# A change to a kernel

A Trainium2 kernel in raw Bass. Each change is traced through the code before it is run; then its result is given, and at the end why.

## The inputs

From the reference program:

~~~python
D_MODEL = 1024
BATCH = 1
SEQ = 256
DEPTH = 1
HEAD_DIM = D_MODEL // 16
GLA_HEADS = 4
GLA_DK = HEAD_DIM // 2
GLA_DV = HEAD_DIM
GLA_GATE_RANK = 16
GLA_GATE_TAU = 16.0
GLA_CHUNK = 64
CONV_CH = 4 * HEAD_DIM
CONV_GROUPS = 4
CONV_WIDTH = 31
DIFF_HEADS = 4
DIFF_D = HEAD_DIM
Q_BLOCK = 128
D_MIX = GLA_HEADS * GLA_DV + CONV_CH + DIFF_HEADS * 2 * DIFF_D
IN_SPLITS = (GLA_HEADS * GLA_DK, GLA_HEADS * GLA_DK, GLA_HEADS * GLA_DV, GLA_GATE_RANK,
             GLA_HEADS * GLA_DV, 2 * CONV_CH, DIFF_HEADS * 2 * DIFF_D,
             DIFF_HEADS * 2 * DIFF_D, DIFF_HEADS * 2 * DIFF_D)
N_IN = sum(IN_SPLITS)
N_GROUPS = 4
EXPERTS_PER_GROUP = 4
N_EXPERTS = N_GROUPS * EXPERTS_PER_GROUP
TOP_K = 2
D_EXPERT = D_MODEL // 4
EPS = 1e-6
DEPTH_2 = 2
HEAD_DIM_2 = D_MODEL // 16
NSA_HEADS = 8
NSA_KV_GROUPS = 2
FOX_HEADS = 4
MOBA_HEADS = 4
MIX_WIDTH = (NSA_HEADS + FOX_HEADS + MOBA_HEADS) * HEAD_DIM_2
ROPE_DIM = HEAD_DIM_2 // 4
ROPE_THETA = 500000.0
CMP_LEN = 32
def setup_inputs(seed=0):
    out = dict(first_inputs(seed))
    for name, value in second_inputs(seed + 1).items():
        if name != "x":
            out[name + "_2"] = value
    return out
def setup_inputs(seed=0):
    import zlib
    import numpy as np
    out = dict(_drawn_inputs(seed))
    spreads = {}
    factors = {'gla_norm_g': 5.258,
     'conv_norm_g': 5.446,
     'conv_norm_b': 8.0,
     'diff_qnorm_g': 2.752,
     'diff_knorm_g': 2.942,
     'diff_lq2': 8.0,
     'diff_subln_g': 2.906,
     'router_group_b': 6.696,
     'router_expert_b': 7.85,
     'norm_g_2': 3.64,
     'b_ada_2': 6.119,
     'fox_fbias_2': 64.0,
     'cmp_pos_2': 7.072}
    for name, (base, spread) in spreads.items():
        noise = np.random.default_rng([zlib.crc32(name.encode()), seed]).standard_normal(out[name].shape)
        drawn = base * np.exp(spread * noise) if base else spread * noise
        out[name] = __import__('jax').numpy.asarray(drawn.astype(out[name].dtype))
    for name, factor in factors.items():
        out[name] = (out[name] * factor).astype(out[name].dtype)
    return out
~~~

## The kernel

This version passes the check below. Parts that the changes do not touch are left out, as marked.

~~~python
import numpy as np
import concourse.bass as bass
from contextlib import ExitStack
from concourse import mybir
ALU = mybir.AluOpType
ACT = mybir.ActivationFunctionType
F32 = mybir.dt.float32
F32R = mybir.dt.float32r
I32 = mybir.dt.int32
X = mybir.AxisListType.X
D = 1024
EPS = 1e-6
UW = 2048
NRAW = 4
NADA = 2
NSPL = 4
# ... lines 17 to 19 left out
M0, MOE = "m0", "moe"
# ... lines 21 to 25 left out
def offsets(table):
    at, out = 0, {}
# ... lines 28 to 31 left out
COFF, NCOL = offsets(COLS)
ROFF, NROW = offsets(ROWS)
CSOFF, NCST = offsets(CONSTS)
class Signal:
    def __init__(self, sem, known):
        self.sem, self.known, self.n, self.at = sem, known, 0, {}
    def done(self, *key):
        self.n += 1
        self.at[key] = self.n
        return self.sem, 1
# ... lines 42 to 63 left out
def unit_order():
# ... lines 65 to 74 left out
    def ffn(l, i):
# ... lines 76 to 88 left out
ORDER = unit_order()
UNIT = {o[:3]: n for n, o in enumerate(ORDER)}
NU = len(ORDER)
STAGES = [M0, MOE] + [s for l in range(2) for s in (("f", l, 0), ("m", l), ("f", l, 1))] + ["end"]
BEFORE = dict(zip(STAGES[1:], STAGES[:-1]))
AFTER = dict(zip(STAGES[:-1], STAGES[1:]))
SCAN_LEVELS = [128, 64, 32, 16, 8, 4, 2, 1]
class Kernel:
# ... lines 97 to 102 left out
    def memory(self, ctx):
# ... lines 104 to 106 left out
        def over(name, shape):
            at = (nc.sbuf_base + 31) // 32 * 32
# ... lines 109 to 111 left out
        self.ps = ctx.enter_context(nc.psum_tensor("ps", [128, 8, 512], F32))[:, :, :]
        self.raw = sb("raw", [128, NRAW, UW])[:, :, :]
        self.whi = sb("whi", [128, NSPL, UW], F32R)[:, :, :]
        self.wlo = sb("wlo", [128, NSPL, UW], F32R)[:, :, :]
# ... lines 116 to 118 left out
        self.hhi = hr[:, 0:2048].rearrange("p (a b) -> p a b", b=256)
        self.hlo = hr[:, 2048:4096].rearrange("p (a b) -> p a b", b=256)
        self.xn = hreg[:, 4096:6144].rearrange("p (a b) -> p a b", a=2)
        self.xnT = hreg[:, 4096:6144].rearrange("p (a b) -> p a b", b=256)
        self.fing = hreg[:, 0:1024]
        ireg, ir = over("ireg", [128, 11264])
        self.ireg = ireg[:, :]
        self.hidhi = ir[:, 0:5632].rearrange("p (a b) -> p a b", b=256)
        self.hidlo = ir[:, 5632:11264].rearrange("p (a b) -> p a b", b=256)
        self.pj1 = ireg[:, 0:5664].rearrange("p (a b) -> p a b", a=2)
        self.pj2 = ireg[:, 0:5688].rearrange("p (a b) -> p a b", a=2)
        self.gateb = ireg[:, 0:4096].rearrange("p (a b) -> p a b", b=256)
        self.selr = ir[0:16, 4096:6144].rearrange("p (a b) -> p a b", b=128)
        self.gth = ir[0:16, 10720:11232].rearrange("p (a b) -> p a b", a=2)
        self.mhid = ir[:, 4096:6144].rearrange("p (a b c d) -> p a b c d", a=2, b=2, c=2)
        at = self.att_at = 5696
        self.apb = ireg[:, at + 1536:at + 3072].rearrange("p (a b c) -> p a b c", a=2, b=2)
        self.apt = ireg[:, at + 3072:at + 4608].rearrange("p (a b c) -> p a b c", a=2, b=2)
        self.frt_at = at + 4608
        areg = ir[:, at + 2048:at + 3968]
        self.ahi = areg[:, 0:960].rearrange("p (a b c) -> p a b c", a=2, b=16)
# ... lines 140 to 142 left out
        self.hT = self.mixf.rearrange("p (a b) -> p a b", b=256)
        self.sil = self.mixf[:, 0:1024].rearrange("p (a b) -> p a b", b=256)
        self.prd = self.mixf[:, 1024:2048].rearrange("p (a b) -> p a b", b=256)
# ... lines 146 to 150 left out
        self.w2 = greg[:, 1024:1792]
# ... lines 152 to 162 left out
        self.st = sb("st", [128, 72])[:, :]
# ... lines 164 to 178 left out
        self.ident, self.ones, self.mask = const("ident"), const("ones"), const("mask")
# ... lines 180 to 186 left out
        self.P = Signal(sem("pe_result"), known[0])
        self.A = Signal(sem("act_result"), known[1])
        self.V = Signal(sem("dve_result"), known[2])
# ... lines 190 to 225 left out
    def load(self, sp, n):
        width, slot = ORDER[n][3], n % NRAW
# ... lines 228 to 238 left out
    def split_act(self, act, n):
        width, m = ORDER[n][3], n % NSPL
# ... lines 241 to 244 left out
    def split_dve(self, dve, n):
        width, m = ORDER[n][3], n % NSPL
# ... lines 247 to 251 left out
    def ahead_act(self, act, n):
        for k in self.splits_at(n):
            self.split_act(act, k)
    def ahead_dve(self, dve, n):
        for k in self.splits_at(n):
            self.split_dve(dve, k)
    def mark(self, who, unit=None):
        if unit is None:
            return self.plan[who].fill(1)
        return self.plan[who].upto(unit - LAG if who in ("pe", "dve") else unit)
    def fill_sp(self, sp, unit=None):
# ... lines 263 to 266 left out
    def fill_pool(self, pool, unit=None):
        P, G = self.P, self.G
        step = self.step(pool, G)
        for n in self.mark("pool", unit):
            half, u = n % 2, n // 2
# ... lines 272 to 289 left out
    def sums_pe(self, pe, keep, free=None):
        us = self.plan["pe"].close(keep)
        for i, u in enumerate(us):
            if i == 0:
                self.sums_free(pe)
                if free is not None:
                    pe.wait_ge(*self.V(*free))
            self.summed = u
            pe.wait_ge(*self.G("ada", 2 * u + 1))
            for k in range(2):
                c = 256 + 2 * i + k
                mm = pe.matmul(self.ps[:, 7, c:c + 1], self.acc[:, u % NACC, 128 * k:128 * k + 128], self.ones[:, 0:1],
                               start=True, stop=True)
            mm.then_inc(*self.P.done("adasum", u))
    def sums_dve(self, dve, keep, behind=None):
        us = self.plan["dve"].close(keep)
        if us:
            c, n = 2 * us[0], 2 * len(us)
            dve.wait_ge(*self.P(*(behind or ("adasum", us[-1]))))
            dve.tensor_tensor(self.mod2[:, c:c + n], self.ps[:, 7, 256:256 + n], self.col("bada")[:, c:c + n], ALU.add)\
                .then_inc(*self.V.done("mod", us[-1]))
            for u in us[:-1]:
                self.V.at["mod", u] = self.V.n
# ... lines 313 to 330 left out
    def square_act(self, act, st, t):
        for c in range(2):
            if st == M0:
                act.wait_ge(self.s_x[t], 16)
            else:
                act.wait_ge(*self.V("x", BEFORE[st], t, c))
            cols = slice(512 * c, 512 * c + 512)
            act.activation(self.xn[:, t, cols], self.x[:, t, cols], ACT.Square, accum_out=self.st[:, 4 + 2 * t + c:5 + 2 * t + c])\
                .then_inc(*self.A.done("sq", st, t, c))
# ... lines 340 to 359 left out
    def norm_pe(self, pe, st, t):
        pe.wait_ge(*self.V("dg", st, t))
        if t == 0:
            self.sums_free(pe)
        for kp in range(4):
            for k in range(2):
                kt = 2 * kp + k
                mm = pe.matmul(self.ps[:, 4 * (1 - t) + kp, 128 * k:128 * k + 128], self.x[:, t, kt * 128:kt * 128 + 128],
                               self.dgt[:, t, :], start=True, stop=True)
            mm.then_inc(*self.P.done("T", st, t, kp))
    def halves(self, kp, t):
        return slice(2 * kp, 2 * kp + 2), slice(128 * t, 128 * t + 128)
    def turned_act(self, act, st, t):
        P, A, V = self.P, self.A, self.V
        g, shift = self.gains(st)
        for kp in range(4):
            c, tk = self.halves(kp, t)
            if kp % 2:
# ... lines 378 to 383 left out
                for k in range(2):
                    kt = 2 * kp + k
# ... lines 386 to 388 left out
                act.wait_ge(*A("hT", st, t, kp))
            else:
                act.wait_ge(*V("hT", st, t, kp))
            act.activation(self.hhi[:, c, tk], self.hT[:, c, tk], ACT.Copy).then_inc(*A.done("hhi", st, t, kp))
    def turned_dve(self, dve, st, t):
        P, A, V = self.P, self.A, self.V
        g, shift = self.gains(st)
        for kp in range(4):
            c, tk = self.halves(kp, t)
            if kp % 2 == 0:
# ... lines 399 to 401 left out
                for k in range(2):
                    kt = 2 * kp + k
                    src = self.ps[:, 4 * (1 - t) + kp, 128 * k:128 * k + 128]
                    if shift is None:
                        ins = dve.tensor_scalar(self.hT[:, kt, tk], src, g[:, kt:kt + 1], None, ALU.mult)
                    else:
                        ins = dve.tensor_scalar(self.hT[:, kt, tk], src, g[:, kt:kt + 1], shift[:, kt:kt + 1], ALU.mult, ALU.add)
                ins.then_inc(*V.done("hT", st, t, kp))
            dve.wait_ge(*A("hhi", st, t, kp))
            dve.tensor_tensor(self.hlo[:, c, tk], self.hT[:, c, tk], self.hhi[:, c, tk].bitcast(F32), ALU.subtract)\
                .then_inc(*V.done("hlo", st, t, kp))
    def split_pe(self, pe, st, t, kt):
# ... lines 414 to 420 stand in the diff
            kt = 4 * half + i
            wh = self.whi[:, m, i * width:i * width + width]
# ... lines 423 to 428 stand in the diff
            pe.matmul(bank, self.hlo[:, kt, tk], wh, start=False, stop=False)
            if t == 0 and i == 0:
                pe.wait_ge(*self.V("lo", n))
            mm = pe.matmul(bank, self.hhi[:, kt, tk], wl, start=False, stop=kt == 7)
        return mm
    @staticmethod
    def proj_bank(c, t):
        return 4 + t if c == 0 else (2 * (c // 512) + t) % 4
    def proj_pe(self, pe, name, st, ncols, after=None):
        P, A, V = self.P, self.A, self.V
        for c in range(0, ncols, 512):
            width = min(512, ncols - c)
            n = UNIT[name, c, 0]
# ... lines 442 to 451 stand in the diff
                            mm.then_inc(*P.done("pj", st, c, 0))
            else:
                for half in range(2):
                    for t in range(2):
                        if half == 0 and c >= 1024:
                            pe.wait_ge(*(A if t == 0 else V)("pj", st, c - 1024))
                        mm = self.proj_mm(pe, st, n + half, half, t, bank[t], width, False)
                        if t == 1:
                            mm.then_inc(*P.done("unit", n + half))
# ... lines 461 to 467 left out
    def out_pe(self, pe, name, st, ns):
        n = UNIT[name, 0, 0]
        for t in range(2):
            for u in range(4):
                if t == 1 and u == 2:
                    self.norm_pe(pe, ns, 0)
                c, half = u // 2, u % 2
# ... lines 475 to 512 left out
    def proj_sp(self, sp, name, ncols, after=None):
# ... lines 514 to 521 left out
    def proj_act(self, act, name, st, ncols, dst, after=None):
        for c in range(0, ncols, 512):
            width = min(512, ncols - c)
# ... lines 525 to 531 left out
    def proj_dve(self, dve, name, st, ncols, move, after=None):
        for c in range(0, ncols, 512):
            width = min(512, ncols - c)
# ... lines 535 to 541 left out
    def attention_pe(self, pe, st, jobs, ready, between=(), free=None):
        P, A, V = self.P, self.A, self.V
# ... lines 544 to 599 left out
    def attention_act(self, act, st, jobs, between=()):
        P, A, V = self.P, self.A, self.V
# ... lines 602 to 621 left out
    def attention_dve(self, dve, st, jobs, emit, between=()):
        P, A, V = self.P, self.A, self.V
# ... lines 624 to 661 left out
        P, A, V = self.P, self.A, self.V
# ... lines 663 to 672 left out
        P, A, V = self.P, self.A, self.V
# ... lines 674 to 705 left out
        P, A, V, G = self.P, self.A, self.V, self.G
        pj, ps, v = self.pj1, self.ps, self.m0_tiles()
        ident = self.ident
# ... lines 709 to 713 left out
        for name, b, lo, n in (("glrT", 6, 512, 16), ("qT", 4, 0, 128), ("kT", 5, 128, 128)):
# ... lines 715 to 783 left out
        P, A, V = self.P, self.A, self.V
# ... lines 785 to 823 left out
        P, A, V, G = self.P, self.A, self.V, self.G
# ... lines 825 to 852 left out
        P, A, V, G = self.P, self.A, self.V, self.G
        pj, ps, v = self.pj1, self.ps, self.m0_tiles()
# ... lines 855 to 925 left out
    def m0_dve(self, dve):
        P, A, V, G = self.P, self.A, self.V, self.G
        pj, ps, v, st = self.pj1, self.ps, self.m0_tiles(), self.st
# ... lines 929 to 1031 left out
        def emit(h, src, ri):
            dst = v["DO"][:, :, 2 * h:2 * h + 2, :].rearrange("p t i d -> p i t d")
            dve.tensor_tensor(dst, src, ri.unsqueeze(3).to_broadcast([128, 2, 2, 128]), ALU.mult).then_inc(*V.done("em", M0, h))
# ... lines 1035 to 1037 left out
        dve.wait_ge(*V("em", M0, 3))
# ... lines 1039 to 1046 left out
        for t in range(2):
            dve.tensor_tensor(self.mix[:, t, 512:1024].rearrange("p (h d) -> p h d", d=128), od[:, 4 * t:4 * t + 4, :],
                              self.row("subg").unsqueeze(1).to_broadcast([128, 4, 128]), ALU.mult).then_inc(*V.done("mix", M0))
        self.turn_dve(dve, M0)
        def add(t, c):
            xs = self.x[:, t, 512 * c:512 * c + 512]
            dve.tensor_tensor(xs, ps[:, 2 * t + c, :], xs, ALU.add).then_inc(*V.done("x", M0, t, c))
        self.out_dve(dve, ("w_out", 0), M0, MOE, add)
    def mean_square(self, dve, y, gs, sq, s, *key):
        step = self.step(dve, self.V)
# ... lines 1057 to 1108 stand in the diff
    def up_dve(self, dve, name, j, st, nth):
# ... lines 1110 to 1116 stand in the diff
        act.wait_ge(*self.P("up", st, j, "a", f))
        if j >= 2:
            act.wait_ge(*self.V("hlo2", st, j - 2, f))
        act.activation(self.sil[:, r, :], self.ps[:, 4 + f, 0:256], ACT.Silu).then_inc(*self.A.done("sil", st, j, f))
    def hidden_act(self, act, st, j, f, hi, free=None):
        r = (2 * j + f) % 4
        act.wait_ge(*self.V("prd", st, j, f))
        if free is not None:
            act.wait_ge(*free)
        act.activation(hi, self.prd[:, r, :], ACT.Copy).then_inc(*self.A.done("hid", st, j, f))
    def hidden_dve(self, dve, st, j, f, hi, lo, gate=None):
        P, A, V = self.P, self.A, self.V
        r = (2 * j + f) % 4
        s, p, bank = self.sil[:, r, :], self.prd[:, r, :], self.ps[:, 6 + f, 0:256]
        if gate is not None:
            dve.wait_ge(*P("up", st, j, "b", f))
            if j >= 2:
                dve.wait_ge(*A("hid", st, j - 2, f))
            dve.tensor_tensor(p, bank, gate, ALU.mult).then_inc(*V.done("gated", st, j, f))
            dve.wait_ge(*V("gated", st, j, f))
            dve.wait_ge(*A("sil", st, j, f))
            dve.tensor_tensor(p, p, s, ALU.mult).then_inc(*V.done("prd", st, j, f))
        else:
            dve.wait_ge(*P("up", st, j, "b", f))
            dve.wait_ge(*A("sil", st, j, f))
            dve.tensor_tensor(p, bank, s, ALU.mult).then_inc(*V.done("prd", st, j, f))
        dve.wait_ge(*A("hid", st, j, f))
        dve.tensor_tensor(lo, p, hi.bitcast(F32), ALU.subtract).then_inc(*V.done("hlo2", st, j, f))
    def down_pe(self, pe, st, n, hidden, ts, first, last):
        P, A, V = self.P, self.A, self.V
        m = n % NSPL
        for t in ts:
            for c in range(2):
                b = 2 * t + c
                for k in range(2):
                    hi, lo = hidden(k, t)
                    wh = self.whi[:, m, k * 1024 + c * 512:k * 1024 + c * 512 + 512]
                    wl = self.wlo[:, m, k * 1024 + c * 512:k * 1024 + c * 512 + 512]
# ... lines 1155 to 1158 left out
                    if b == 0 and k == 0:
                        pe.wait_ge(*V("lo", n))
                    mm = pe.matmul(self.ps[:, b, :], hi, wl, start=False, stop=last and k == 1)
                if b == 3:
                    mm.then_inc(*P.done("unit", n))
                    P.at["down", st, t, c] = P.n
                elif last:
                    mm.then_inc(*P.done("down", st, t, c))
    def mhid_of(self, e, f):
        return self.mhid[:, e % 2, 0, f, :], self.mhid[:, e % 2, 1, f, :]
    def moe_units(self):
        return [(e, e - 1 if e else None) for e in range(16)]
    def router_pe(self, pe, t, b):
        pe.wait_ge(*self.A("hT", MOE, t, 3))
        pe.wait_ge(*self.V("hT", MOE, t, 2))
        if t == 0:
            pe.wait_ge(self.s_rw, 16)
        for kt in range(8):
            mm = pe.matmul(self.ps[:, b, 0:20], self.hT[:, kt, t * 128:t * 128 + 128], self.rw[:, kt, :], start=kt == 0, stop=kt == 7)
        mm.then_inc(*self.P.done("lg", t))
    def moe_pe(self, pe):
        P, A, V = self.P, self.A, self.V
# ... lines 1181 to 1186 stand in the diff
            tr.then_inc(*P.done("gT"))
            pe.wait_ge(*V("glo"))
            for p in range(8):
                if p >= 4:
                    pe.wait_ge(*(A if p % 2 else V)("gb", p - 4))
                for k in range(2):
                    o, one = ps[:, p % 4, 256 * k:256 * k + 256], self.selr[:, 2 * p + k, :]
                    pe.matmul(o, one, self.gth[:, 0, :], start=True, stop=False)
# ... lines 1195 to 1208 stand in the diff
        self.moe_down_pe(pe, 14, (1,))
        self.norm_pe(pe, ("f", 0, 0), 0)
        self.moe_down_pe(pe, 15, (1,))
    def moe_down_pe(self, pe, e, ts):
        if e == 0:
            pe.wait_ge(*self.A("gb", 7))
            pe.wait_ge(*self.V("gb", 6))
        if 0 in ts:
            pe.wait_ge(*self.A("hid", MOE, e, 1))
            pe.wait_ge(*self.V("hlo2", MOE, e, 1))
        def hidden(k, t):
            hi, lo = self.mhid_of(e, k)
# ... lines 1221 to 1224 left out
    def moe_sp(self, sp):
        for e, back in self.moe_units():
            for part in "ab":
                self.loads_at(sp, UNIT[("moe", e), part, 0])
                self.fill_sp(sp, UNIT[("moe", e), part, 0])
            if back is not None:
                self.loads_at(sp, UNIT["down", back, 0])
                self.fill_sp(sp, UNIT["down", back, 0])
# ... lines 1233 to 1238 stand in the diff
        P, A, V = self.P, self.A, self.V
        f = self.frt
        act.wait_ge(self.s_cst2, 16)
        act.wait_ge(*P("lg", 1))
        act.activation(self.selr, self.sel16, ACT.Copy).then_inc(*A.done("selr"))
        e8, tmp = f(60, [128, 2, 4]), f(102, [128, 2, 4])
        act.wait_ge(*V("g8"))
        act.activation(e8, e8, ACT.Exp).then_inc(*A.done("g8"))
        act.wait_ge(*V("el"))
# ... lines 1248 to 1255 stand in the diff
            act.wait_ge(*P("gb", p))
            act.activation(self.gateb[:, 2 * p:2 * p + 2, :].rearrange("p a b -> p (a b)"), self.ps[:, p % 4, :], ACT.Copy)\
                .then_inc(*A.done("gb", p))
        act.dma_start(self.w2, self.io["cw2"]).then_inc(self.s_cw2, 16)
        for e, back in self.moe_units():
            if e:
                self.ahead_act(act, UNIT[("moe", e), "a", 0])
# ... lines 1263 to 1271 stand in the diff
        self.square_act(act, ns, 0)
        self.turned_act(act, ns, 0)
        self.ahead_act(act, UNIT["down", 15, 0])
        self.square_act(act, ns, 1)
        self.turned_act(act, ns, 1)
# ... lines 1277 to 1285 left out
        return mx
    def moe_dve(self, dve):
        P, A, V = self.P, self.A, self.V
        ps, f = self.ps, self.frt
        step = self.step(dve, V)
        lg = f(0, [128, 2, 20])
        for t, b in ((0, 7), (1, 3)):
            dve.wait_ge(*P("lg", t))
            step(dve.tensor_tensor(lg[:, t, :], ps[:, b, 0:20], self.row("rb"), ALU.add), "lgr")
        goh, e8, pg = f(52, [128, 2, 4]), f(60, [128, 2, 4]), f(68, [128, 2])
        four = lambda a: a.unsqueeze(2).to_broadcast([128, 2, 4])
        mx = self.first_max_dve(dve, step, goh, lg[:, :, 0:4])
        dve.tensor_tensor(e8, lg[:, :, 0:4], four(mx), ALU.subtract).then_inc(*V.done("g8"))
        dve.wait_ge(*A("g8"))
        step(dve.tensor_reduce(pg, e8, X, ALU.add))
        step(dve.reciprocal(pg, pg))
        es, tmp = f(70, [128, 2, 4, 4]), f(102, [128, 2, 4])
# ... lines 1303 to 1309 left out
        dve.tensor_tensor(tmp, tmp, four(m1), ALU.subtract).then_inc(*V.done("el"))
# ... lines 1311 to 1319 left out
        step(dve.tensor_tensor(den, den, pg, ALU.mult))
        step(dve.tensor_tensor(oh2, oh2, four(m2), ALU.mult))
        step(dve.tensor_tensor(oh1, oh1, oh2, ALU.add))
        step(dve.tensor_tensor(oh1, oh1, four(den), ALU.mult))
        for t in range(2):
# ... lines 1325 to 1330 stand in the diff
        dve.wait_ge(*A("ghi"))
        dve.tensor_tensor(self.gth[:, 1, :], gT, self.gth[:, 0, :].bitcast(F32), ALU.subtract).then_inc(*V.done("glo"))
        for p in (0, 2, 4, 6):
            dve.wait_ge(*P("gb", p))
            dve.tensor_copy(self.gateb[:, 2 * p:2 * p + 2, :].rearrange("p a b -> p (a b)"), ps[:, p % 4, :])\
                .then_inc(*V.done("gb", p))
        dve.wait_ge(*A("gb", 7))
        dve.wait_ge(*V("gb", 6))
# ... lines 1339 to 1346 stand in the diff
        self.mark("dve", UNIT["down", 15, 0])
        for t in range(2):
            for c in range(2):
                xs = self.x[:, t, 512 * c:512 * c + 512]
                dve.wait_ge(*P("down", MOE, t, c))
                dve.tensor_tensor(xs, ps[:, 2 * t + c, :], xs, ALU.add).then_inc(*V.done("x", MOE, t, c))
            self.rstd_dve(dve, ("f", 0, 0), t)
            self.turned_dve(dve, ("f", 0, 0), t)
# ... lines 1355 to 1371 stand in the diff
        st = ("f", l, i)
        if 0 in ts:
            pe.wait_ge(*self.A("hid", st, j, 1))
            pe.wait_ge(*self.V("hlo2", st, j, 1))
        def hidden(k, t):
            tk = slice(128 * t, 128 * t + 128)
            return self.hidhi[:, 2 * j + k, tk], self.hidlo[:, 2 * j + k, tk]
        n = UNIT[("w2", l, i), j, 0]
        self.down_pe(pe, st, n, hidden, ts, j == 0, j == 10)
        if 1 in ts:
            self.mark("pe", n)
    def ffn_sp(self, sp, l, i):
        for j in range(11):
            for part in "ab":
                self.loads_at(sp, UNIT[("ffn", l, i), part, j])
                self.fill_sp(sp, UNIT[("ffn", l, i), part, j])
        for j in range(11):
# ... lines 1389 to 1394 stand in the diff
        st = ("f", l, i)
        for j in range(11):
            if (l, i, j) == (0, 0, 3):
# ... lines 1398 to 1451 stand in the diff
    def gate_rows_pe(self, pe, st, b):
        for c in range(2):
            for k in range(4):
                if c == 0 and k == 0:
# ... lines 1456 to 1465 left out
    def gate_rows_act(self, act, st, b):
        for c in range(2):
            act.wait_ge(*self.P("gr", st, c))
            act.activation(self.gbc[:, 512 * c:512 * c + 512], self.ps[:, b + c, :], ACT.Copy).then_inc(*self.A.done("gbc", st, c))
    def gated_add(self, dve, st, t, c, bank):
# ... lines 1471 to 1474 left out
        dve.tensor_tensor(tmp, bank, self.gbc[:, cols], ALU.mult).then_inc(*self.V.done("ga", st, t, c))
# ... lines 1476 to 1554 left out
    def mixer_pe(self, pe, l):
        P, A, V = self.P, self.A, self.V
        st, v, ps, pj = ("m", l), self.mixer_tiles(), self.ps, self.pj2
        ident = self.ident
        def hooks(c):
# ... lines 1560 to 1563 left out
            if c == 1024:
                pe.wait_ge(*A("gbc", st, 1))
                for kv in range(2):
                    for g in range(2):
                        for t in range(2):
# ... lines 1569 to 1571 left out
                            tr = pe.transpose(ps[:, 4 + kv, (2 * g + t) * 128:(2 * g + t) * 128 + 128], dup, ident)
                    tr.then_inc(*P.done("zz", st, kv))
            if c in (1536, 2048):
                kv = c // 512 - 3
                for half in range(2):
# ... lines 1577 to 1584 left out
                    for k in range(8):
                        kt = 8 * half + k
                        wh, wl = self.whi[:, m, 256 * k:256 * k + 256], self.wlo[:, m, 256 * k:256 * k + 256]
# ... lines 1588 to 1591 left out
            if c == 2560:
                pe.wait_ge(*A("hg", st, 1))
                for kv in range(2):
                    for k in range(2):
                        tr = pe.transpose(ps[:, 6, 256 * kv + 128 * k:256 * kv + 128 * k + 30], v["hg"][:, kv, 128 * k:128 * k + 128],
# ... lines 1597 to 1609 left out
        for hp in range(2):
# ... lines 1611 to 1613 left out
            for j in range(2):
                for t in range(2):
                    tr = pe.transpose(ps[:, hp, (2 * j + t) * 128:(2 * j + t) * 128 + 128],
# ... lines 1617 to 1620 left out
        for n, (t, c) in enumerate(((0, 768), (1, 768), (0, 1024), (1, 1024))):
            tr = pe.transpose(ps[:, 2, 128 * n:128 * n + 128], pj[:, t, c:c + 128], ident)
# ... lines 1623 to 1639 left out
        for n, (base, name) in enumerate(self.TURNS):
            for j in range(2):
# ... lines 1642 to 1646 left out
                for k, (t, c) in enumerate(((0, 0), (1, 0), (0, 256), (1, 256))):
                    a = base + 128 * j + c
                    tr = pe.transpose(ps[:, 6 + j, 128 * k:128 * k + 128], pj[:, t, a:a + 128], ident)
# ... lines 1650 to 1660 left out
        def compressed():
# ... lines 1662 to 1664 left out
            for b in range(4):
                if b >= 2:
                    pe.wait_ge(*A("PC", st, b - 2))
                for j in range(4):
                    tr = pe.transpose(ps[0:15, 6 + b % 2, 128 * j:128 * j + 128], v["S16"][:, 4 * b + j, :], ident)
                tr.then_inc(*P.done("PC", st, b))
# ... lines 1671 to 1681 left out
        self.out_pe(pe, ("w_out2", l), st, AFTER[st])
    def mixer_sp(self, sp, l):
        def hooks(c):
            if c in (1536, 2048):
                for half in range(2):
                    self.loads_at(sp, UNIT[("cw1", l), c // 512 - 3, half])
# ... lines 1688 to 1693 stand in the diff
        P, A, V = self.P, self.A, self.V
        st, v, ps, pj = ("m", l), self.mixer_tiles(), self.ps, self.pj2
        def hooks(c):
            if c == 512:
                self.gate_rows_act(act, st, 4)
                for t in range(2):
# ... lines 1700 to 1702 left out
                    act.activation(v["DU"][:, t], src, ACT.Copy).then_inc(*A.done("du", st, t))
            if c == 1024:
                act.wait_ge(*V("A", st))
                act.activation(self.ahi, v["A"], ACT.Copy).then_inc(*A.done("Ah", st))
            if c in (1536, 2048):
# ... lines 1708 to 1710 left out
                act.wait_ge(*P("unit", UNIT[("cw1", l), kv, 1]))
# ... lines 1712 to 1714 left out
        act.activation(v["KS"].rearrange("p a b -> p (a b)"), ps[:, 2, :], ACT.Copy).then_inc(*A.done("KS", st))
# ... lines 1716 to 1735 left out
        P, A, V = self.P, self.A, self.V
        st, v, ps, pj = ("m", l), self.mixer_tiles(), self.ps, self.pj2
# ... lines 1738 to 1764 left out
                            dve.tensor_tensor(v["A"][:, kv, 8 * m:8 * m + 8, 15 * g:15 * g + 15], z,
                                              p.unsqueeze(2).to_broadcast([128, 8, 15]), ALU.add).then_inc(*V.done("A", st))
                dve.wait_ge(*A("Ah", st))
                dve.tensor_tensor(self.alo, v["A"], self.ahi.bitcast(F32), ALU.subtract).then_inc(*V.done("Al", st))
# ... lines 1769 to 1904 left out
        at, n = CSOFF[name]
# ... lines 1906 to 1929 left out
    kind, at = name if isinstance(name, tuple) and len(name) == 2 else (name, None)
# ... lines 1931 to 1946 left out
    for n, (name, part, j, width) in enumerate(ORDER):
# ... lines 1948 to 1958 left out
        at, n = COFF[name]
# ... lines 1960 to 1972 left out
        at, n = ROFF[name]
# ... lines 1974 to 1989 left out
    w2 = inp["cmp_w2_2"].reshape(2, 2, 2, 128, 64)
# ... lines 1991 to 2036 left out
~~~

## The check

Each version is built for the chip and then run in the instruction-level simulator with its race detector on. The run must end, and the outputs must be finite and agree with the reference within bounds. A version can fail by a data race, a semaphore race, a deadlock, NaN or inf, wrong values, a read of memory that it has not written, or a refusal by the build. The simulator fills memory that was never written with NaN and refuses most reads of bytes that still belong to an earlier tile.

## Change 1, to the kernel above

~~~diff
--- before.py
+++ after.py
@@ -414,7 +414,7 @@
         if kt % 2 == 0:
             pe.wait_ge(*self.A("hhi", st, t, kt // 2))
             pe.wait_ge(*self.V("hlo", st, t, kt // 2))
-    def proj_mm(self, pe, st, n, half, t, bank, width, first):
+    def proj_mm(self, pe, st, n, half, t, bank, width, first, middle=None):
         m = n % NSPL
         tk = slice(128 * t, 128 * t + 128)
         for i in range(4):
@@ -423,6 +423,8 @@
             wl = self.wlo[:, m, i * width:i * width + width]
             if first:
                 self.split_pe(pe, st, t, kt)
+            if i == 1 and middle is not None:
+                middle()
             if t == 0 and i == 0:
                 pe.wait_ge(*self.A("hi", n))
             pe.matmul(bank, self.hhi[:, kt, tk], wh, start=kt == 0, stop=False)
@@ -442,10 +444,11 @@
             bank = [self.ps[:, self.proj_bank(c, t), 0:width] for t in range(2)]
             if c == 0:
                 for t in range(2):
-                    if t == 1 and st != M0:
-                        self.norm_pe(pe, st, 1)
                     for half in range(2):
-                        mm = self.proj_mm(pe, st, n + half, half, t, bank[t], width, True)
+                        middle = None
+                        if st != M0 and t == 0 and half == 1:
+                            middle = lambda: self.norm_pe(pe, st, 1)
+                        mm = self.proj_mm(pe, st, n + half, half, t, bank[t], width, True, middle)
                         if t == 1:
                             mm.then_inc(*P.done("unit", n + half))
                         elif half == 1:
@@ -1057,52 +1060,104 @@
         step(dve.tensor_tensor(sq, y, y, ALU.mult))
         step(dve.tensor_reduce(s, sq, X, ALU.add))
         dve.tensor_scalar(s, s, 1.0 / gs, EPS, ALU.mult, ALU.add).then_inc(*self.V.done(*key))
-    def up_tile(self, pe, st, n, f, b, tk, first=None):
+    def up_tile(self, pe, n, f, b):
         P, A, V = self.P, self.A, self.V
         m = n % NSPL
-        o = self.ps[:, b, tk]
+        o = self.ps[:, b, 0:256]
         for kt in range(8):
             c = kt * 256 + f * 128
             wh, wl = self.whi[:, m, c:c + 128], self.wlo[:, m, c:c + 128]
-            if first is not None and f == 0:
-                self.split_pe(pe, st, first, kt)
             if f == 0 and kt == 0:
                 pe.wait_ge(*A("hi", n))
-            pe.matmul(o, wh, self.hhi[:, kt, tk], start=kt == 0, stop=False)
-            pe.matmul(o, wh, self.hlo[:, kt, tk], start=False, stop=False)
+            pe.matmul(o, wh, self.hhi[:, kt, :], start=kt == 0, stop=False)
+            pe.matmul(o, wh, self.hlo[:, kt, :], start=False, stop=False)
             if f == 0 and kt == 0:
                 pe.wait_ge(*V("lo", n))
-            mm = pe.matmul(o, wl, self.hhi[:, kt, tk], start=False, stop=kt == 7)
+            mm = pe.matmul(o, wl, self.hhi[:, kt, :], start=False, stop=kt == 7)
         return mm
+    def first_up_pe(self, pe, st, n, t, b, middle=None):
+        A, V = self.A, self.V
+        m = n % NSPL
+        tk = slice(128 * t, 128 * t + 128)
+        o = self.ps[:, b, 256 * t:256 * t + 256]
+        for kt in range(8):
+            wh, wl = self.whi[:, m, kt * 256:kt * 256 + 256], self.wlo[:, m, kt * 256:kt * 256 + 256]
+            self.split_pe(pe, st, t, kt)
+            if kt == 0:
+                pe.wait_ge(*A("hi", n))
+                if b == 4 and t == 0:
+                    pe.wait_ge(*V("hT", st, 0, 2))
+            if kt == 4 and middle is not None:
+                middle()
+            pe.matmul(o, self.hhi[:, kt, tk], wh, start=kt == 0, stop=False)
+            pe.matmul(o, self.hlo[:, kt, tk], wh, start=False, stop=False)
+            if kt == 0:
+                pe.wait_ge(*V("lo", n))
+            mm = pe.matmul(o, self.hhi[:, kt, tk], wl, start=False, stop=kt == 7)
+        return mm
+    def first_pe(self, pe, name, st, router=None):
+        P = self.P
+        na, nb = UNIT[name, "a", 0], UNIT[name, "b", 0]
+        def second():
+            self.norm_pe(pe, st, 1)
+            if router is not None:
+                router()
+        self.first_up_pe(pe, st, na, 0, 4)
+        self.first_up_pe(pe, st, nb, 0, 6, second)
+        self.first_up_pe(pe, st, na, 1, 4).then_inc(*P.done("unit", na))
+        self.mark("pe", na)
+        self.first_up_pe(pe, st, nb, 1, 6).then_inc(*P.done("unit", nb))
+        self.mark("pe", nb)
+    def first_turn_pe(self, pe, st):
+        pe.wait_ge(*self.V("prd", st, 0, 1))
+        for f in range(2):
+            for t in range(2):
+                tr = pe.transpose(self.ps[:, 2 - f, 128 * t:128 * t + 128], self.prd[:, t, 128 * f:128 * f + 128], self.ident)
+        tr.then_inc(*self.P.done("hidT", st))
+    def first_act(self, act, st):
+        act.wait_ge(*self.P("unit", self.first_unit(st, "a")))
+        act.activation(self.sil[:, 0:2, :].rearrange("p a b -> p (a b)"), self.ps[:, 4, :], ACT.Silu).then_inc(*self.A.done("sil", st, 0, 0))
+        self.A.at["sil", st, 0, 1] = self.A.n
+    def first_hidden_act(self, act, st, f, hi):
+        if f == 0:
+            act.wait_ge(*self.P("hidT", st))
+        act.activation(hi, self.ps[:, 2 - f, 0:256], ACT.Copy).then_inc(*self.A.done("hid", st, 0, f))
+    def first_dve(self, dve, st, gate=None):
+        V = self.V
+        s, p, bank = self.sil[:, 0:2, :], self.prd[:, 0:2, :], self.ps[:, 6, :].rearrange("p (a b) -> p a b", a=2)
+        dve.wait_ge(*self.P("unit", self.first_unit(st, "b")))
+        dve.wait_ge(*self.A("sil", st, 0, 1))
+        if gate is None:
+            dve.tensor_tensor(p, bank, s, ALU.mult).then_inc(*V.done("prd", st, 0, 0))
+        else:
+            for t in range(2):
+                dve.scalar_tensor_tensor(p[:, t], bank[:, t], gate[t], s[:, t], ALU.mult, ALU.mult).then_inc(*V.done("prd", st, 0, 0))
+        V.at["prd", st, 0, 1] = V.n
+    def first_hidden_dve(self, dve, st, f, hi, lo):
+        dve.wait_ge(*self.A("hid", st, 0, f))
+        dve.tensor_tensor(lo, self.ps[:, 2 - f, 0:256], hi.bitcast(F32), ALU.subtract).then_inc(*self.V.done("hlo2", st, 0, f))
+    @staticmethod
+    def first_unit(st, part):
+        return UNIT[("moe", 0) if st == MOE else ("ffn", st[1], st[2]), part, 0]
     def up_pe(self, pe, name, j, st, nth, middle=None):
         P, A, V = self.P, self.A, self.V
         n = UNIT[name, "a", j]
-        if nth == 0:
-            for t in range(2):
-                if t == 1:
-                    self.norm_pe(pe, st, 1)
-                for f in range(2):
-                    mm = self.up_tile(pe, st, n, f, 4 + f, slice(128 * t, 128 * t + 128), t)
-                    if t == 1:
-                        mm.then_inc(*(P.done("up", st, nth, "a", 0) if f == 0 else P.done("unit", n)))
-        else:
-            for f in range(2):
-                pe.wait_ge(*A("sil", st, nth - 1, f))
-                mm = self.up_tile(pe, st, n, f, 4 + f, slice(0, 256))
-                mm.then_inc(*(P.done("up", st, nth, "a", 0) if f == 0 else P.done("unit", n)))
+        for f in range(2):
+            pe.wait_ge(*A("sil", st, nth - 1, f))
+            mm = self.up_tile(pe, n, f, 4 + f)
+            mm.then_inc(*(P.done("up", st, nth, "a", 0) if f == 0 else P.done("unit", n)))
         P.at["up", st, nth, "a", 1] = P.n
         self.mark("pe", n)
+        if nth == 1:
+            self.first_turn_pe(pe, st)
         if middle is not None:
             middle()
         n = UNIT[name, "b", j]
         for f in range(2):
             if f == 1:
-                if nth == 0 and st == MOE:
-                    pe.wait_ge(*V("lgr"))
-                self.sums_pe(pe, 0, None if nth == 0 else ("prd", st, nth - 1, 1))
-            if nth:
-                pe.wait_ge(*V("prd", st, nth - 1, f))
-            mm = self.up_tile(pe, st, n, f, 6 + f, slice(0, 256))
+                self.sums_pe(pe, 0, ("prd", st, nth - 1, 1))
+            pe.wait_ge(*V("prd", st, nth - 1, f))
+            mm = self.up_tile(pe, n, f, 6 + f)
             mm.then_inc(*(P.done("up", st, nth, "b", 0) if f == 0 else P.done("unit", n)))
         P.at["up", st, nth, "b", 1] = P.n
         self.mark("pe", n)
@@ -1110,7 +1165,8 @@
         self.ahead_dve(dve, UNIT[name, "a", j])
         self.mark("dve", UNIT[name, "a", j])
         self.ahead_dve(dve, UNIT[name, "b", j])
-        self.sums_dve(dve, 0, ("up", st, nth, "b", 1))
+        if nth:
+            self.sums_dve(dve, 0, ("up", st, nth, "b", 1))
         self.mark("dve", UNIT[name, "b", j])
     def silu_act(self, act, st, j, f):
         r = (2 * j + f) % 4
@@ -1181,6 +1237,7 @@
         ps = self.ps
         def gates():
             pe.wait_ge(*V("es"))
+            pe.wait_ge(*V("hlo2", MOE, 0, 1))
             for t in range(2):
                 tr = pe.transpose(ps[0:16, 3, 128 * t:128 * t + 128], self.frt(70, [128, 2, 4, 4])[:, t].rearrange("p a b -> p (a b)"),
                                   self.ident)
@@ -1195,14 +1252,10 @@
                     mm = pe.matmul(o, one, self.gth[:, 1, :], start=False, stop=True)
                 mm.then_inc(*P.done("gb", p))
         self.router_pe(pe, 0, 7)
-        for e in range(16):
-            middle = None
-            if e == 0:
-                middle = lambda: self.router_pe(pe, 1, 3)
-            if e == 1:
-                middle = gates
-            self.up_pe(pe, ("moe", e), 0, MOE, e, middle)
-            if 1 <= e < 15:
+        self.first_pe(pe, ("moe", 0), MOE, lambda: self.router_pe(pe, 1, 3))
+        for e in range(1, 16):
+            self.up_pe(pe, ("moe", e), 0, MOE, e, gates if e == 1 else None)
+            if e < 15:
                 self.moe_down_pe(pe, e - 1, (0, 1))
         self.moe_down_pe(pe, 14, (0,))
         self.moe_down_pe(pe, 15, (0,))
@@ -1233,6 +1286,7 @@
         self.loads_at(sp, UNIT["down", 15, 0])
         self.fill_sp(sp, UNIT["down", 15, 0])
     def moe_pool(self, pool):
+        pool.wait_ge(*self.V("hlo", MOE, 1, 3))
         self.fill_pool(pool, UNIT["down", 15, 0] - 6)
         self.norm_pool(pool, ("f", 0, 0))
     def moe_act(self, act):
@@ -1248,8 +1302,9 @@
         act.activation(tmp, tmp, ACT.Exp).then_inc(*A.done("el"))
         self.ahead_act(act, UNIT[("moe", 0), "a", 0])
         self.ahead_act(act, UNIT[("moe", 0), "b", 0])
+        self.first_act(act, MOE)
         for k in range(2):
-            self.silu_act(act, MOE, 0, k)
+            self.first_hidden_act(act, MOE, k, self.mhid_of(0, k)[0])
         act.wait_ge(*V("gTc"))
         act.activation(self.gth[:, 0, :], f(160, [16, 256]), ACT.Copy).then_inc(*A.done("ghi"))
         for p in (1, 3, 5, 7):
@@ -1263,9 +1318,9 @@
                 self.ahead_act(act, UNIT[("moe", e), "b", 0])
                 for k in range(2):
                     self.silu_act(act, MOE, e, k)
-            for k in range(2):
-                free = P("unit", UNIT["down", e - 2, 0]) if e >= 2 else P("gb", 7)
-                self.hidden_act(act, MOE, e, k, self.mhid_of(e, k)[0], free)
+                for k in range(2):
+                    free = P("unit", UNIT["down", e - 2, 0]) if e >= 2 else P("gb", 7)
+                    self.hidden_act(act, MOE, e, k, self.mhid_of(e, k)[0], free)
             if back is not None:
                 self.ahead_act(act, UNIT["down", back, 0])
         ns = ("f", 0, 0)
@@ -1325,6 +1380,9 @@
             dve.tensor_tensor(es[:, t], goh[:, t].unsqueeze(2).to_broadcast([128, 4, 4]),
                               oh1[:, t].unsqueeze(1).to_broadcast([128, 4, 4]), ALU.mult).then_inc(*V.done("es"))
         self.up_dve(dve, ("moe", 0), 0, MOE, 0)
+        self.first_dve(dve, MOE, [es[:, t, 0, 0:1] for t in range(2)])
+        for k in range(2):
+            self.first_hidden_dve(dve, MOE, k, *self.mhid_of(0, k))
         gT = f(160, [16, 256])
         dve.wait_ge(*P("gT"))
         dve.tensor_copy(gT, ps[0:16, 3, 0:256]).then_inc(*V.done("gTc"))
@@ -1339,8 +1397,8 @@
         for e, back in self.moe_units():
             if e:
                 self.up_dve(dve, ("moe", e), 0, MOE, e)
-            for k in range(2):
-                self.hidden_dve(dve, MOE, e, k, *self.mhid_of(e, k), gate=self.gateb[:, e, :])
+                for k in range(2):
+                    self.hidden_dve(dve, MOE, e, k, *self.mhid_of(e, k), gate=self.gateb[:, e, :])
             if back is not None:
                 self.ahead_dve(dve, UNIT["down", back, 0])
                 self.mark("dve", UNIT["down", back, 0])
@@ -1355,17 +1413,18 @@
         self.ahead_dve(dve, UNIT["down", 15, 0])
     def ffn_pe(self, pe, l, i):
         st = ("f", l, i)
-        for j in range(11):
+        self.first_pe(pe, ("ffn", l, i), st)
+        for j in range(1, 11):
             self.up_pe(pe, ("ffn", l, i), j, st, j)
             if j == 8:
                 self.gate_rows_pe(pe, st, 0)
         pe.wait_ge(*self.A("gbc", st, 1))
-        for j in range(8):
+        for j in range(7):
             self.ffn_down_pe(pe, l, i, j, (0, 1))
             self.sums_pe(pe, 0, ("prd", st, 10, 1) if j == 0 else None)
         for t in range(2):
-            for j in range(8, 11):
-                if t == 1 and j == 10 and st != STAGES[-2]:
+            for j in range(7, 11):
+                if t == 1 and j == 9 and st != STAGES[-2]:
                     self.norm_pe(pe, AFTER[st], 0)
                 self.ffn_down_pe(pe, l, i, j, (t,))
     def ffn_down_pe(self, pe, l, i, j, ts):
@@ -1389,6 +1448,7 @@
             self.loads_at(sp, UNIT[("w2", l, i), j, 0])
             self.fill_sp(sp, UNIT[("w2", l, i), j, 0])
     def ffn_pool(self, pool, l, i):
+        pool.wait_ge(*self.V("hlo", ("f", l, i), 1, 3))
         self.fill_pool(pool, UNIT[("w2", l, i), 10, 0] - 6)
         self.norm_pool(pool, AFTER["f", l, i])
     def ffn_act(self, act, l, i):
@@ -1398,54 +1458,70 @@
                 self.rope_tables_act(act)
             for part in "ab":
                 self.ahead_act(act, UNIT[("ffn", l, i), part, j])
-            for k in range(2):
-                self.silu_act(act, st, j, k)
-            for k in range(2):
-                self.hidden_act(act, st, j, k, self.hidhi[:, 2 * j + k, :])
+            if j == 0:
+                self.first_act(act, st)
+            else:
+                for k in range(2):
+                    self.silu_act(act, st, j, k)
+            if j == 1:
+                for k in range(2):
+                    self.first_hidden_act(act, st, k, self.hidhi[:, k, :])
+            if j:
+                for k in range(2):
+                    self.hidden_act(act, st, j, k, self.hidhi[:, 2 * j + k, :])
             if j == 8:
                 self.gate_rows_act(act, st, 0)
-        for j in range(8):
+        for j in range(7):
             self.ahead_act(act, UNIT[("w2", l, i), j, 0])
-        ns, n = AFTER[st], UNIT[("w2", l, i), 8, 0]
+        ns, n = AFTER[st], UNIT[("w2", l, i), 7, 0]
+        self.square_act(act, ns, 0)
         self.ahead_act(act, n)
-        self.square_act(act, ns, 0)
-        self.ahead_act(act, n + 1)
         if ns != "end":
             self.turned_act(act, ns, 0)
+        self.ahead_act(act, n + 1)
         self.square_act(act, ns, 1)
         self.ahead_act(act, n + 2)
         if ns != "end":
             self.turned_act(act, ns, 1)
+        self.ahead_act(act, n + 3)
     def ffn_dve(self, dve, l, i):
         st = ("f", l, i)
         for j in range(11):
             if (l, i, j) == (0, 0, 3):
                 self.rope_tables_dve(dve)
             self.up_dve(dve, ("ffn", l, i), j, st, j)
-            for k in range(2):
-                self.hidden_dve(dve, st, j, k, self.hidhi[:, 2 * j + k, :], self.hidlo[:, 2 * j + k, :])
+            if j == 0:
+                self.first_dve(dve, st)
+            if j == 1:
+                for k in range(2):
+                    self.first_hidden_dve(dve, st, k, self.hidhi[:, k, :], self.hidlo[:, k, :])
+            if j:
+                for k in range(2):
+                    self.hidden_dve(dve, st, j, k, self.hidhi[:, 2 * j + k, :], self.hidlo[:, 2 * j + k, :])
             if j == 6:
                 self.gate_rows_dve(dve, st, l, 2 * i)
-        for j in range(8):
+        for j in range(7):
             n = UNIT[("w2", l, i), j, 0]
             self.ahead_dve(dve, n)
             self.mark("dve", n)
             self.sums_dve(dve, 0)
-        ns, n = AFTER[st], UNIT[("w2", l, i), 8, 0]
-        self.ahead_dve(dve, n)
+        ns, n = AFTER[st], UNIT[("w2", l, i), 7, 0]
         for t in range(2):
             for c in range(2):
                 dve.wait_ge(*self.P("down", st, t, c))
                 self.gated_add(dve, st, t, c, self.ps[:, 2 * t + c, :])
             self.rstd_dve(dve, ns, t)
             if t == 0:
-                self.ahead_dve(dve, n + 1)
+                self.ahead_dve(dve, n)
             if ns == "end":
                 self.final_dve(dve, t)
             else:
                 self.turned_dve(dve, ns, t)
+            if t == 0:
+                self.ahead_dve(dve, n + 1)
         self.ahead_dve(dve, n + 2)
-        for j in range(8, 11):
+        self.ahead_dve(dve, n + 3)
+        for j in range(7, 11):
             self.mark("dve", UNIT[("w2", l, i), j, 0])
     def diagonals(self):
         return self.xn[:, 0, :].rearrange("p (a b) -> p a b", b=128)
@@ -1688,6 +1764,7 @@
         self.proj_sp(sp, ("w_in2", l), 2844, hooks)
         self.out_sp(sp, ("w_out2", l))
     def mixer_pool(self, pool, l):
+        pool.wait_ge(*self.V("hlo", ("m", l), 1, 3))
         self.fill_pool(pool, UNIT[("w_out2", l), 512, 1] - 6)
         self.norm_pool(pool, AFTER["m", l])
     def mixer_act(self, act, l):
~~~

### Trace

1. Hunks in order.
   - `proj_mm`: gains `middle`, called at i == 1.
   - `proj_pe`: `norm_pe(st, 1)` (banks 0-3) moves into t = 0, half 1.
   - `up_tile`: loses its `tk` form.
   - `first_up_pe`, `first_pe`: tokens on partitions, banks 4 and 6, columns 256t..256t+255.
   - `first_turn_pe`: transposes `prd` slots 0-1 into banks 2 and 1.
   - `first_act`, `first_dve`: banks 4 and 6, `sil` and `prd` slots 0-1.
   - `first_hidden_*`: banks 2 and 1 into hi and lo.
   - `up_pe`: only nth >= 1; the `lgr` wait goes.
   - `up_dve`: no sums at nth 0.
   - `gates`: waits for `hlo2` of expert 0.
   - `moe_pe`, `moe_act`, `moe_dve`: expert 0 takes the first path, before the gates.
   - `moe_pool`, `ffn_pool`, `mixer_pool`: wait for `hlo(st, 1, 3)`.
   - `ffn_*`: the late `w2` group becomes 7..10, and the splits around the norm are reordered.

2. Does the second half of a bank destroy the first? `first_up_pe` for t = 0 fills bank 4 columns 0..255 over kt = 0..7; t = 1 later starts at columns 256..511 with `start=kt == 0`. The Trainium skill (PSUM) states that a first matmul clears bits of the whole bank, not data, and that an open group would lose its sum. The t = 0 group ended at kt = 7 and nothing is added to it later, so the data stays. The same holds for bank 6.

3. Can the first tiles hit banks still being read? `norm_pe(st, 0)` uses banks 4..7. Bank 4 is read by the vector engine for kp = 0; `split_pe` waits for `hlo(st, 0, 0)`, which follows it. Bank 6 is written only after all eight kt of bank 4, when the waits for every kp of t = 0 have passed. Banks 5 and 7 are not targets. `norm_pe(st, 1)` on banks 0-3 waits for `dg`. Closed.

4. Do `sil` and `prd` overwrite `hT`, which shares `mixf`? `first_act` waits for `unit` of part a, issued after the t = 1 tile, whose `split_pe` calls waited for all `hhi` and `hlo` of t = 1. Both router passes come earlier on TensorE, where matmuls complete in program order. Closed.

5. Orientation: `first_up_pe` has tokens as the stationary operand, so the output is [token, hidden]. `prd[:, t, 128f:128f+128]` turned goes to columns 128t of bank 2 - f, giving [hidden, token], which `hidhi[:, k, :]` and `mhid_of(0, k)` expect. The gate is now one value per token partition, `es[:, t, 0, 0:1]`, a legal pointer scalar. `scalar_tensor_tensor` has one PSUM tensor input (`bank`); `s` is in SBUF. Closed.

6. Removed `lgr` wait: bank 7 is next written in `up_pe` with nth = 1, behind `prd(MOE, 0, 1)`, later on the vector engine than the logits. Bank 3 is rewritten in `gates` behind `es`. Banks 1 and 2 are reused by the `gb` matmuls; `pe.wait_ge(*V("hlo2", MOE, 0, 1))` orders the readers, and the vector engine waited for `hid` before reading. PSUM is safe here.

7. What SBUF does expert 0 now write before the gates? The vanished wait is the question: the old scalar-engine loop gave expert 0 `free = P("gb", 7)`, and the vector engine waited for `A("gb", 7)` first. `first_hidden_act(act, MOE, k, self.mhid_of(0, k)[0])` has no such wait. The layout is
   `self.selr = ir[0:16, 4096:6144]...b=128` and `self.mhid = ir[:, 4096:6144]...a=2, b=2, c=2`.
   The two are the same columns on partitions 0-15. Four leading-index blocks of 256 serve each e % 2:
   - e = 0, hi, f = 0: 4096..4351, `selr` slots 0-1.
   - e = 0, hi, f = 1: 4352..4607, slots 2-3.
   - e = 0, lo, f = 0: 4608..4863, slots 4-5.
   - e = 0, lo, f = 1: 4864..5119, slots 6-7.

8. Is `selr` still needed at that point? Scalar-engine order in `moe_act`: `act.activation(self.selr, self.sel16, ACT.Copy)`, the exponentials, `first_act`, both `first_hidden_act`, and only then `ghi`. On TensorE, `up_pe` with e = 1 runs part a, `first_turn_pe` (which releases `hidT`), then `gates`. `gates` waits for `hlo2(MOE, 0, 1)`, so all four blocks have been overwritten. The `gb` loop then reads `one = self.selr[:, 2 * p + k, :]`:
   - p = 0: slots 0 and 1, now expert 0's hi hidden values.
   - p = 3: slots 6 and 7, now lo residuals.
   - p = 4..7: slots 8..15, columns 5120..6143, intact until expert 1's hidden values, which wait for `gb` 7.
   No printed line restores `selr` between. The accesses are ordered by `hid`, `hlo2` and the new wait, so this is not a race: wrong but written, finite bytes are read on every schedule.

9. Effect: `gateb` rows 0..7 become products of hidden values with the gate table instead of selected rows. Row 0 is no longer consumed, since expert 0 uses `es`. Rows 1..7 enter through `gate=self.gateb[:, e, :]`. Experts 1..7 of 16 get meaningless multipliers instead of mostly zero weights; the sum goes into `x` and through the later stages.

10. Could a hang come earlier? In the MoE, TensorE now needs part b's hi and lo before `norm_pe(MOE, 1)`; the splits that `splits_at` names and the lines of the preceding output stage are left out. In `ffn_act`, `square_act(ns, 0)` now precedes the split call at `w2` 7. It needs `down(st, 0, c)`, thus unit `w2` 10 split. This works if the call at unit 6 already covers unit 10, a distance of four; at three it would block. That distance is in left-out lines. The vector engine's order (the call at 8 before the t = 1 add, covering the next stage's second unit) also fits four. A hang stays possible, not shown.

11. Pool waits: `hlo(st, 1, 3)` depends on `norm_pe(st, 1)` and on the first two units. For `ffn_pool` and `mixer_pool`, the previous pool stage already filled up to six units before its end. How far weight loads run ahead is left out; no cycle appears in the printed lines. Deferring the sums of nth 0 keeps the marks matched: both sides mark a0, b0 and a1 before closing.

12. Weighing: the overlap of `mhid` for expert 0 with `selr` slots 0..7 is certain from printed lines, and ordered, so it gives finite wrong gates. The split distance is the only rival and rests on unseen lines. The forecast is wrong values.

Verdict before the run: it gives wrong values (chance of passing: 4 in 100).

### Result

The version failed with a data race.

~~~text
RaceCondition: Single-core race (core 0)
READ(ireg) without proper synchronization with prior op WRITE(ireg) which is DVE instruction #223, but this READ is only synchronized with DVE instructions through #222.
Prior Instruction I-3547 : DVE TensorTensor wait:S[dve_result]>=208 out=[dt.float32@ireg_set+10374:[[11264, 128], [1, 16]]] in=[dt.float32@ireg_set+10356:[[11264, 128], [1, 4], [0, 4]], dt.float32@ireg_set+10416:[[11264, 128], [0, 4], [1, 4]]] op=AluOpType.mult  update:S[dve_result]++1
Current Instruction I-3555 : DVE TensorScalarPtr wait:S[act_result]>=201 out=[dt.float32@mix_set+1024:[[2048, 128], [1, 256]]] in=[dt.float32@ps_set+3072:[[4096, 128], [1, 256]], dt.float32@ireg_set+10374:[[11264, 128], [1, 1]], dt.float32@mix_set:[[2048, 128], [1, 256]]] op0=AluOpType.mult reverse0=False op1=AluOpType.mult reverse1=False apply_transpose=False is_tensor_scalar_addr=False is_scalar_tensor_tensor=True is_tensor_tensor_scan=False negate_second_output=False  update:S[dve_result]++1
~~~

## Trying a fix

The message pairs a write and a read, both on the vector engine. Instruction #223, I-3547, multiplies the group and expert weights into `es[:, 1]`: `ireg` column 10374 is `frt_at` 10304 plus 70, and it ends with `V.done("es")`. I-3555 is the new `scalar_tensor_tensor` for t = 0, whose pointer scalar is that column. `first_dve` waits only for TensorE and `sil`, so the added call lacks a wait for `es`. Steps 7 and 8 name a second fault that this one hid: expert 0's hidden values overwrite `selr` before `gb` reads it. The repair here lets the hidden writes follow `gb` 7. Banks 1 and 2 then hold the transposes meanwhile, so `gb` must alternate between banks 0 and 3 and `gates` must not wait for `hlo2`. Moving `selr` would rest on the unseen use of other columns.

~~~diff
--- before.py
+++ after.py
@@ -1238,5 +1238,4 @@
         def gates():
             pe.wait_ge(*V("es"))
-            pe.wait_ge(*V("hlo2", MOE, 0, 1))
             for t in range(2):
                 tr = pe.transpose(ps[0:16, 3, 128 * t:128 * t + 128], self.frt(70, [128, 2, 4, 4])[:, t].rearrange("p a b -> p (a b)"),
@@ -1245,8 +1244,8 @@
             pe.wait_ge(*V("glo"))
             for p in range(8):
-                if p >= 4:
-                    pe.wait_ge(*(A if p % 2 else V)("gb", p - 4))
+                if p >= 2:
+                    pe.wait_ge(*(A if p % 2 else V)("gb", p - 2))
                 for k in range(2):
-                    o, one = ps[:, p % 4, 256 * k:256 * k + 256], self.selr[:, 2 * p + k, :]
+                    o, one = ps[:, 3 * (p % 2), 256 * k:256 * k + 256], self.selr[:, 2 * p + k, :]
                     pe.matmul(o, one, self.gth[:, 0, :], start=True, stop=False)
                     mm = pe.matmul(o, one, self.gth[:, 1, :], start=False, stop=True)
@@ -1304,13 +1303,13 @@
         self.ahead_act(act, UNIT[("moe", 0), "b", 0])
         self.first_act(act, MOE)
-        for k in range(2):
-            self.first_hidden_act(act, MOE, k, self.mhid_of(0, k)[0])
         act.wait_ge(*V("gTc"))
         act.activation(self.gth[:, 0, :], f(160, [16, 256]), ACT.Copy).then_inc(*A.done("ghi"))
         for p in (1, 3, 5, 7):
             act.wait_ge(*P("gb", p))
-            act.activation(self.gateb[:, 2 * p:2 * p + 2, :].rearrange("p a b -> p (a b)"), self.ps[:, p % 4, :], ACT.Copy)\
+            act.activation(self.gateb[:, 2 * p:2 * p + 2, :].rearrange("p a b -> p (a b)"), self.ps[:, 3, :], ACT.Copy)\
                 .then_inc(*A.done("gb", p))
         act.dma_start(self.w2, self.io["cw2"]).then_inc(self.s_cw2, 16)
+        for k in range(2):
+            self.first_hidden_act(act, MOE, k, self.mhid_of(0, k)[0])
         for e, back in self.moe_units():
             if e:
@@ -1381,7 +1380,6 @@
                               oh1[:, t].unsqueeze(1).to_broadcast([128, 4, 4]), ALU.mult).then_inc(*V.done("es"))
         self.up_dve(dve, ("moe", 0), 0, MOE, 0)
+        dve.wait_ge(*V("es"))
         self.first_dve(dve, MOE, [es[:, t, 0, 0:1] for t in range(2)])
-        for k in range(2):
-            self.first_hidden_dve(dve, MOE, k, *self.mhid_of(0, k))
         gT = f(160, [16, 256])
         dve.wait_ge(*P("gT"))
@@ -1391,8 +1389,10 @@
         for p in (0, 2, 4, 6):
             dve.wait_ge(*P("gb", p))
-            dve.tensor_copy(self.gateb[:, 2 * p:2 * p + 2, :].rearrange("p a b -> p (a b)"), ps[:, p % 4, :])\
+            dve.tensor_copy(self.gateb[:, 2 * p:2 * p + 2, :].rearrange("p a b -> p (a b)"), ps[:, 0, :])\
                 .then_inc(*V.done("gb", p))
         dve.wait_ge(*A("gb", 7))
         dve.wait_ge(*V("gb", 6))
+        for k in range(2):
+            self.first_hidden_dve(dve, MOE, k, *self.mhid_of(0, k))
         for e, back in self.moe_units():
             if e:
~~~

The wait covers both `es` writes. The scalar engine writes expert 0's hidden values after `gb` 7, the last read of `selr`; the residuals follow `hid`. Banks 0 and 3 are each rewritten only after their copy, and banks 1 and 2 stay untouched until `moe_down_pe`, which waits for `hid` and `hlo2`. No wait cycle appears in printed lines. The remaining risk is a hang or race in the feed-forward stages, whose split distance is left out. Chance of passing: 76 in 100.

The patched version deadlocked.

~~~text
DeadlockException: Deadlock detected!
simulate(): machine quiescent with 46 timeline(s) still parked — deadlock:
  core 0 I-11743: parked on DeviceAcquire { device: Engine { engine: PE, component: WAIT_STAGE }, role: OTHER, parts: DeviceParts { mask: 65535, mode: 0 } }
  core 0 I-11743: parked on SemWait { wait: SyncWait { sync_type: semaphore, id: 101, ant_name: Some("act_result"), wait_mode: sem_ge_imm, wait_value: Some(409), wait_reg: None }, receive_overhead_ns: 29 }
  core 0 I-11744: parked on DeviceAcquire { device: Engine { engine: PE, component: WAIT_STAGE }, role: OTHER, parts: DeviceParts { mask: 65535, mode: 0 } }
  core 0 I-11746: parked on DeviceAcquire { device: Engine { engine: PE, component: WAIT_STAGE }, role: OTHER, parts: DeviceParts { mask: 65535, mode: 0 } }
[cut]
~~~

### A second try, on top of the first

The first fault and the `selr` fault are gone, and a deadlock that the first hid now shows. The message, which is cut, parks TensorE on `act_result` at least 409. Counted on from `sil` at 201, with two increments taken for the unseen `rope_tables_act`, 409 is the split behind `square_act(act, ns, 0)` in the first feed-forward stage. So each call likely splits three units ahead: the call at `w2` 7 supplies unit 10. The t = 0 pass of units 7..10 needs it before `down(st, 0, c)`, which `square_act` awaits, so both wait for ever. `ffn_dve` has the same slip before `gated_add`, and there the next stage's second unit must be split before `turned_dve` for t = 1. Both sequences must move one call earlier.

~~~diff
--- before.py
+++ after.py
@@ -1475,14 +1475,14 @@
             self.ahead_act(act, UNIT[("w2", l, i), j, 0])
         ns, n = AFTER[st], UNIT[("w2", l, i), 7, 0]
+        self.ahead_act(act, n)
         self.square_act(act, ns, 0)
-        self.ahead_act(act, n)
+        self.ahead_act(act, n + 1)
         if ns != "end":
             self.turned_act(act, ns, 0)
-        self.ahead_act(act, n + 1)
+        self.ahead_act(act, n + 2)
         self.square_act(act, ns, 1)
-        self.ahead_act(act, n + 2)
+        self.ahead_act(act, n + 3)
         if ns != "end":
             self.turned_act(act, ns, 1)
-        self.ahead_act(act, n + 3)
     def ffn_dve(self, dve, l, i):
         st = ("f", l, i)
@@ -1507,4 +1507,5 @@
             self.sums_dve(dve, 0)
         ns, n = AFTER[st], UNIT[("w2", l, i), 7, 0]
+        self.ahead_dve(dve, n)
         for t in range(2):
             for c in range(2):
@@ -1513,5 +1514,5 @@
             self.rstd_dve(dve, ns, t)
             if t == 0:
-                self.ahead_dve(dve, n)
+                self.ahead_dve(dve, n + 1)
             if ns == "end":
                 self.final_dve(dve, t)
@@ -1519,6 +1520,5 @@
                 self.turned_dve(dve, ns, t)
             if t == 0:
-                self.ahead_dve(dve, n + 1)
-        self.ahead_dve(dve, n + 2)
+                self.ahead_dve(dve, n + 2)
         self.ahead_dve(dve, n + 3)
         for j in range(7, 11):
~~~

At distance three the call at 7 needs only unit 6 finished, so unit 10 is ready for the t = 0 pass. The calls at 8 and 9 need units 7 and 8, which finish before `norm_pe`; they supply the next stage's first two units before its second norm. The call at 10 needs unit 9, finished before t = 1 is added. The distance is inferred, and the table of gate sums and pool loads in later stages stays a risk. Chance of passing: 77 in 100.

The patched version passed the check.

The run confirms the patches together; no run tested the `selr` hunks alone, and the patched version was not run on a chip. The `es` wait cures the race. Try 1 says "into `es[:, 1]`"; column 10374 is `es[:, 0]`. Try 2's split distance and its place for 409 were guesses at left-out lines. Given up: expert 0's hidden copies before the gates, and two of four `gb` banks.

## Why change 1 failed

The rule comes from the message and the Trainium skill: program order on VectorE does not make a same-engine read after write safe. In the printed lines the finished gates in `es` were formerly read by TensorE alone, behind `pe.wait_ge(*V("es"))` in `gates`; the vector engine took gates from `gateb`.

The deadlock has its own rule: a split that a group of matmuls needs must be issued before its engine waits for that group's result. Before the change the t = 0 pass took units 8..10, and the split call at `w2` 7 was the last of the loop `for j in range(8)`, before `square_act`. The change widened the group to 7..10 and put the call at 7 behind the wait for its result. The run with the calls moved forward fits a split distance of three, which stays only likely, since the lines are left out.

On a chip, the skill measured a stale per-partition scalar for consecutive operations and found that one intervening VectorE operation removes it. The t = 1 write stands between the t = 0 pair, and the t = 0 product between the t = 1 pair. So this race probably does no harm there, not run, though the measurement is no guarantee.

The trace in hindsight. Step 5 went wrong. It closed `es[:, t, 0, 0:1]` as "a legal pointer scalar" after checking shape and memory, and never asked which wait orders its writer. The printed `first_dve` has waits on P and A only. Step 12 therefore ranked wrong values first and missed the race met earlier.

Steps 7 and 8 recount correctly. The shared columns of `selr` and expert 0's `mhid` are a second fault that no run showed; the patched version lacks it, since those values are written after `gb` 7.

Step 10 named the right danger: "at three it would block". The deadlock and the passing run bear that out as the likely distance. Step 12 left it as a rival on unseen lines, which was fair, but the reordered calls deserved more weight.

To carry over. When a change gives a VectorE or ScalarE result a new reader on the same engine, such as a per-partition scalar, look for a wait before the read that covers that result's count, directly or through another engine; a wait kept on another engine's former read does not cover it. When a change moves a call that feeds later matmuls behind a wait for their result, count how far ahead the call works.
